# A change to a kernel

A Trainium2 kernel in raw Bass. Each change is traced through the code before it is run; then its result is given, and at the end why.

## The inputs

From the reference program:

~~~python
D_MODEL = 1024
BATCH = 1
SEQ = 256
DEPTH = 1
CHUNK = 64
N_MEM = 256
A_HEADS = 8
A_HEAD_DIM = 64
A_WIDTH = A_HEADS * A_HEAD_DIM
DECAY_LORA = 64
AAA_LORA = 64
GATE_LORA = 128
LNX_EPS = 64e-5
B_BLOCKS = 8
B_WIDTH = 512
B_BLOCK_DIM = B_WIDTH // B_BLOCKS
B_CONV = 4
LRU_C = 8.0
X_HEADS = 4
X_HEAD_DIM = D_MODEL // X_HEADS
D_FF = 2816
FFN_CONV = 3
NORM_EPS = 1e-6
RWKV_COLS = 3 * A_WIDTH + DECAY_LORA + AAA_LORA + GATE_LORA
P_IN = RWKV_COLS + 2 * B_WIDTH + 2 * D_MODEL
DEPTH_2 = 2
Q_BLOCK = 128
EPS = 1e-6
NEG_INF = -1e30
ROPE_THETA = 500000.0
RET_THETA = 10000.0
RET_HEADS = 4
RET_DK = 64
RET_DV = 128
MLA_HEADS = 8
MLA_Q_RANK = 256
MLA_KV_RANK = 128
MLA_NOPE = 64
MLA_ROPE = 32
MLA_DV = 64
DIFF_HEADS = 4
DIFF_HD = 64
DIFF_ROT = DIFF_HD // 4
N_BRANCH = 3
BRANCH_WIDTH = 512
CROSS_HEADS = 4
CROSS_HD = D_MODEL // CROSS_HEADS
IN_WIDTH = sum(IN_SPLITS)
_drawn_inputs = setup_inputs
def setup_inputs(seed=0):
    out = dict(first_inputs(seed))
    for name, value in second_inputs(seed + 1).items():
        if name != "x":
            out[name + "_2"] = value
    return out
def setup_inputs(seed=0):
    import zlib
    import numpy as np
    out = dict(_drawn_inputs(seed))
    spreads = {}
    factors = {'k_k': 7.45,
     'lnx_b': 3.18,
     'b_rg_a': 8.0,
     'b_rg_x': 8.0,
     'norm_x_g': 5.622,
     'norm_mem_g': 3.348,
     'ffn_conv_b': 2.949,
     'mla_q_norm_2': 8.0,
     'mla_kv_norm_2': 4.313,
     'diff_lambda_2': 5.016}
    for name, (base, spread) in spreads.items():
        noise = np.random.default_rng([zlib.crc32(name.encode()), seed]).standard_normal(out[name].shape)
        drawn = base * np.exp(spread * noise) if base else spread * noise
        out[name] = __import__('jax').numpy.asarray(drawn.astype(out[name].dtype))
    for name, factor in factors.items():
        out[name] = (out[name] * factor).astype(out[name].dtype)
    return out
~~~

## The kernel

This version passes the check below. Parts that the changes do not touch are left out, as marked.

~~~python
import math
from contextlib import ExitStack
import numpy as np
import concourse.bass as bass
from concourse import mybir
F32 = mybir.dt.float32
F32R = mybir.dt.float32r
I32 = mybir.dt.int32
ALU = mybir.AluOpType
ACT = mybir.ActivationFunctionType
AX = mybir.AxisListType
MUL, ADD, SUB, MAX, MIN = ALU.mult, ALU.add, ALU.subtract, ALU.max, ALU.min
T = 256
# ... lines 14 to 19 left out
class Count:
    def __init__(self, sem):
        self.sem, self.n, self.at, self.known = sem, 0, {}, False
    def done(self, *names):
        self.n += 1
        for name in names:
            self.at[name] = self.n
        return self.sem, 1
    def mark(self, *name):
        self.at[name] = self.n
    def now(self):
        return self.sem, self.n
    def after(self, *name):
        return self.sem, self.at[name] if self.known else 1
    def restart(self):
        self.n, self.known = 0, True
class Banks:
# ... lines 37 to 40 left out
        self.order, self.held, self.inside, self.bank, self.former = list(range(len(self.tensors))), set(), {}, {}, {}
# ... lines 42 to 49 left out
    def release(self, *name):
        b = self.bank[name]
        self.held.discard(b)
        self.order.remove(b)
        self.order.append(b)
    def of(self, *name):
        return self.tensors[self.bank[name]]
    def free(self, count, *name):
        self.ended.setdefault(name, {})[count] = count.now()
# ... lines 59 to 61 left out
    def then_inc(self, sem, n):
        return self
    def wait_ge(self, sem, n):
        return self
    def matmul(self, *a, **k):
        return self
    def transpose(self, *a, **k):
        return self
# ... lines 70 to 93 left out
    def put(self, *step):
        if self.still:
            self.quiet.add(len(self.steps))
        self.steps.append(step)
# ... lines 98 to 167 left out
def order():
# ... lines 169 to 297 left out
    o.fill.append([[("px", n)] + [("px_out", n // 2)] * (n % 2) for n in range(4)])
    o.fill.append([[("py", n)] + [("py_out", n // 2)] * (n % 2) for n in range(4)])
    o.fill.append([[("begin_side", rglru)] + [("gate1", 0)]])
    o.fill.append([[("gate1", n)] + [("gate1_out", n // 2)] * (n % 2) for n in range(1, 16)])
    o.put("km")
    for p in range(5):
        o.put("inputs", 0, p)
        if p < 4:
            o.filler(1)
    o.aside.insert(0, [("inputs", 1, p) for p in range(5)])
    for hf in range(2):
        if hf:
            o.flush(("inputs", 1))
            o.aside.append([("end", 0, p) for p in range(6)])
        o.put("scaled", hf)
        o.filler(2)
# ... lines 314 to 320 stand in the diff
        o.put("gv", hf)
        o.filler(1)
        o.put("solve", hf)
        for c in range(4):
            o.side()
            o.filler(1)
            o.put("chunk", hf, c)
    o.side(10 ** 6)
    o.aside.append([("end", 1, p) for p in range(6)])
# ... lines 330 to 361 left out
def mixer(o, l, head, prepare):
    s = ("m", l)
    def tiles(name, n, out=None, turns=()):
# ... lines 365 to 425 left out
    for at, (m, n) in enumerate(order2):
# ... lines 427 to 439 left out
def const_columns():
    p = np.arange(128)
    s, t = p[:, None], p[None, :]
    same = (s // 64) == (t // 64)
    c = {}
# ... lines 445 to 457 stand in the diff
    c["scan"] = scan
    ind = np.zeros((128, 128))
    ind[0, :64] = ind[64, :64] = 1.0
    c["ind"] = ind
    neg = np.zeros((128, 128))
    neg[0, 64:] = neg[64, 64:] = -1e30
    c["neg"] = neg
    def rope(blocks, theta, dim):
        perm, inv, sign = np.zeros((128, 128)), np.zeros((128, 1)), np.zeros((128, 1))
        f = (1.0 / (np.float32(theta) ** (np.arange(0, dim, 2, dtype=np.float32) / np.float32(dim)))).astype(np.float32)
        for at, half in blocks:
# ... lines 469 to 474 left out
    for n, (blocks, theta, dim) in enumerate((
# ... lines 476 to 478 left out
    )):
        perm, inv, sign = rope(blocks, theta, dim)
        c[f"perm{n}"], c[f"inv{n}"], c[f"sign{n}"] = perm, inv, sign
    e = np.zeros((128, 8))
    for i, v in enumerate((1e-6, 4e-6, 64e-5, PI / 2, 1.0, 0.0)):
# ... lines 484 to 486 left out
def decay_table():
    lg = np.log(np.float32(1.0) - np.float32(2.0) ** (np.float32(-5.0) - np.arange(4, dtype=np.float32))).astype(np.float64)
    m, n = np.arange(256)[:, None], np.arange(256)[None, :]
    out = []
    for h in range(4):
        d = np.exp(lg[h] * np.where(m // 64 == n // 64, abs(n - m), n - m)) * (m // 64 <= n // 64) * 64 ** -0.5
        out.append(np.concatenate([d[:128], d[128:, 128:]], 1))
# ... lines 494 to 500 stand in the diff
VECS1 = (("b_in", 38), ("mu_shift", 14), ("w0", 4), ("a0", 4), ("k_k", 4), ("k_a", 4), ("r_k", 4),
         ("lnx_g", 4), ("lnx_b", 4), ("conv_b_w", 16), ("conv_b_b", 4), ("b_rg_a", 4), ("b_rg_x", 4),
# ... lines 503 to 508 left out
NCST = sum(CONST_W[n] for n in CONST_NAMES)
NMSK = sum(CONST_W[n] for n in MASK_NAMES)
# ... lines 511 to 513 left out
POST_ROW = {s: i for i, s in enumerate(NORM_ROWS + ["f"])}
PRE_ROW = {s: 9 + i for i, s in enumerate(NORM_ROWS + ["x0", "c", "f"])}
# ... lines 516 to 526 left out
class Memory:
    def __init__(self, nc, ctx):
# ... lines 529 to 543 left out
        def at(name, kb, shape, dt=F32):
            off = low + (int(kb * 1024) + 31) // 32 * 32
            size = 4
            for d in shape[1:]:
                size *= d
            assert off + size <= nc.sbuf_top, (name, off + size, nc.sbuf_top)
            return nc.alloc_sbuf_tensor_at(name, shape, dt, offset=off)
        def two(name, kb, step, shape, dt=F32):
            return [at(f"{name}{i}", kb + step * i, shape, dt) for i in range(2)]
        full8, half, four = [128, 8, T], [128, 2, T], [128, 4, T]
        self.K, self.VV = at("K", 0, full8), at("VV", 8, [128, 2, 1024])
        self.mems = [[at("mem" + x, kb, full8), at("mh" + x, kb2, full8, F32R), at("ml" + x, kb2 + 8, full8, F32R),
                      at("smm" + x, kb3, [128, T]), at("rbm" + x, kb3 + 1, [128, T]), at("rcm" + x, kb3 + 2, [128, 2])]
                     for x, kb, kb2, kb3 in (("a", 16, 24, 40), ("b", 90.5, 58.5, 42.5))]
        self.Yg, self.prow, self.Xn = at("Yg", 98.6, [128, 1024]), at("prow", 102.6, [128, 1024]), at("Xn", 106.6, [128, 2, 1024])
        self.row = at("row", 114.75, [128, 1024])
        self.HH, self.HL = at("HH", 42.5, [128, 22, T], F32R), at("HL", 64.5, [128, 22, T], F32R)
        self.GP = two("GP", 86.5, 2.04, [128, 2, T + 2])
        self.CV, self.UP = two("CV", 90.57, 2, half), two("UP", 94.57, 2, half)
        self.posi, self.posf, self.kf = at("posi", 98.6, [128, T], I32), at("posf", 99.6, [128, T]), at("kf", 100.6, [128, T])
# ... lines 564 to 576 stand in the diff
        self.km, self.w8 = at("km", 52.25, [128, 4]), at("w8", 52.5, [128, 8, 4])
        self.msk = at("msk", 53, [128, NMSK - 1024])
        self.GG, self.BO, self.YA = two("GG", 58, 2, half), two("BO", 62, 2, half), two("YA", 66, 2, half)
        self.YH, self.YL = two("YH", 62, 2, half, F32R), two("YL", 58, 2, half, F32R)
        self.PX, self.PY = at("PX", 70, [128, 4, T + 3]), at("PY", 74.1, four)
# ... lines 582 to 584 left out
        self.sqw, self.scan, self.sqx = at("sqw", 112.3, four), at("scan", 116.3, [128, 512]), at("sqx", 118.3, four)
        self.XB, self.Ag, self.Xg, self.TH = (at(n, 94.2 + 4 * i, four) for i, n in enumerate(("XB", "Ag", "Xg", "TH")))
        self.BH, self.BL = at("BH", 110.2, four, F32R), at("BL", 114.2, four, F32R)
        self.sq1, self.rc1 = at("sq1", 118.3, half), at("rc1", 120.3, half)
        def cross(x, q, oh, e, s4):
            return {"Q": at("Q" + x, q, full8), "OH": at("OH" + x, oh, full8, F32R), "OL": at("OL" + x, oh + 8, full8, F32R),
                    "E": two("Ec" + x, e, 2, [128, 2, 256]), "PT": two("PTc" + x, e + 4, 2, [128, 2, 256]),
                    "s4": two("s4c" + x, s4, 0.0625, [128, 8])}
        self.cross = [cross("a", 43, 60, 51, 59), cross("b", 50.5, 74.5, 98.6, 93)]
        self.QA, self.SQ, self.RQ, self.RV = at("QA", 42.5, four), at("SQ", 46.5, four), at("RQ", 50.5, four), at("RV", 54.5, [128, 2, 512])
        self.RG, self.DQ, self.DV = at("RG", 58.5, four), at("DQ", 62.5, full8), at("DV", 70.5, [128, 2, 512])
        self.MQ, self.MK, self.MV = at("MQ", 74.5, full8), at("MK", 82.5, full8), at("MV", 90.5, [128, 2, 512])
        self.tmp = two("tmp", 94.5, 2, half)
# ... lines 598 to 600 left out
        self.DT, self.PR = at("DT", 98.6, [128, 4, 384]), two("PR", 104.6, 1.5, [128, 384])
        self.OR, self.lam = at("OR", 107.6, four), at("lam", 111.7, [128, 8])
        self.s4 = [at(f"s4{i}", 111.75 + i * 0.0625, [128, 8]) for i in range(4)]
        self.E, self.EE, self.PT = two("E", 112, 2, [128, 2, 256]), two("EE", 42.5, 2, [128, 2, 256]), two("PT", 94.5, 2, [128, 2, 256])
        self.BRH = [at(f"BRH{n}", kb, four, F32R) for n, kb in enumerate((50.5, 8, 74.5))]
        self.BRL = [at(f"BRL{n}", kb + 4, four, F32R) for n, kb in enumerate((50.5, 8, 74.5))]
        self.MG = at("MG", 82.5, full8)
        self.C, place = {}, 0
        for n in CONST_NAMES:
            self.C[n] = self.cst[:, place:place + CONST_W[n]]
            place += CONST_W[n]
# ... lines 612 to 616 left out
        a = VEC_AT[name][0] + i
        return self.vec[:, a:a + 1]
    def per(self, what, tb):
# ... lines 620 to 625 stand in the diff
YA, YB, YR, YS, XA, XB, XR, XS = 0, 4, 6, 8, 12, 16, 18, 20
def pair(bank):
# ... lines 628 to 633 stand in the diff
    return ap.unsqueeze(1).broadcast_to([ap.shape[0], n, w])
def tensor_program(e, m, c, banks, plan, started):
    pe, act, dve, pool = c.pe, c.act, c.dve, c.pool
    C = m.C
    plan.clear()
    def bank_for(*name, hold=False):
        bank = banks.take(*name, hold=hold)
        for emptied in banks.emptied(*name):
            e.wait_ge(*emptied)
        return bank
    def tile(*spec):
        i = len(plan)
        plan.append(spec)
# ... lines 647 to 653 left out
    def plain(o, l, r, *names, start=True, stop=True):
        mm = e.matmul(o, l, r, start=start, stop=stop, skip_group_check=True)
        if names:
            mm.then_inc(*pe.done(*names))
    def product(o, specs, hs, ls, *name, first=True, last=True, ready=None):
        for k, spec in enumerate(specs):
# ... lines 660 to 663 left out
            end = k == len(specs) - 1
# ... lines 665 to 668 left out
            if names:
                mm.then_inc(*pe.done(*names))
    def half(stage, n, specs, hs, ls, ready=None):
        bank = bank_for(*stage, n // 2, hold=True) if n % 2 == 0 else banks.of(*stage, n // 2)
# ... lines 673 to 676 left out
    def moving(stage, s, spec, K, hs, ls, ready=None):
        per = (K + 1) // 2
# ... lines 679 to 682 left out
        for k in range(part * 2, min(K, part * 2 + 2)):
# ... lines 684 to 689 left out
            for tb in range(2):
# ... lines 691 to 695 left out
                end = k == K - 1
                names = [(*stage, col, tb)] * end + [("unit", i // UT)] * (tb == 1 and (i + 3) % UT == UT - 1)
                if names:
                    mm.then_inc(*pe.done(*names))
# ... lines 700 to 717 left out
    def outward_product(s, k, tb, col, i, hs, ls, first, *names):
# ... lines 719 to 724 left out
        if names:
            mm.then_inc(*pe.done(*names))
# ... lines 727 to 739 left out
        at = {}
# ... lines 741 to 751 left out
    def turned_row(s, tb):
        for j in range(2):
# ... lines 754 to 758 left out
            t.then_inc(*pe.done(("tx", s, tb, j)))
# ... lines 760 to 763 left out
        bank = bank_for(*name)
# ... lines 765 to 768 left out
        bank = bank_for(*name)
# ... lines 770 to 773 left out
    def head(stage, part):
# ... lines 775 to 781 left out
        for k in (2 * part, 2 * part + 1):
            if k % 4 == 0:
                e.wait_ge(*dve.after("L", s, 1, k // 4))
            for n in range(4):
# ... lines 786 to 792 left out
                if names:
                    mm.then_inc(*pe.done(*names))
# ... lines 795 to 818 left out
        bank = bank_for("kn", j)
# ... lines 820 to 822 left out
    def lora_up(n):
        if n == 0:
            blank(4)
        name, rows, at, x = (("w_lora_up", 64, 0, 0), ("a_lora_up", 64, 64, 0), ("g_lora_up", 128, 0, 1))[n // 4]
        half(("lora_up",), n, [((name, 0, 0, rows, 128 * (n % 4), 128, at, 0),)], [m.WH[:, x, :]], [m.WL[:, x, :]],
# ... lines 828 to 832 left out
    def inputs(hf, p):
        if p < 4:
            return
        bank = bank_for("bonus", hf)
        e.wait_ge(*dve.after("rk", hf))
        plain(bank[:, 0:T], C["bd"], m.sqw[:, 2 * hf, :])
        plain(bank[:, T:2 * T], C["bd"], m.sqw[:, 2 * hf + 1, :], ("bonus", hf))
    def turned(hf):
        AR, VF = m.AR[hf], m.halves[hf]["VF"]
        for x in (3, 1, 2, 0):
            bank = bank_for("turned", hf, x)
            bv = pair(bank)
            e.wait_ge(*dve.after(("ka", "bt", "kt", "vf")[x], hf))
            for i in range(2):
                for b in range(2):
                    src = (AR[:, i, b, 0, :] if x == 0 else m.BT[:, i, 128 * b:128 * b + 128] if x == 1 else
# ... lines 849 to 898 stand in the diff
        for g in range(2):
            e.wait_ge(*dve.after("xt", hf, 5, g))
        bv = pair(bank)
# ... lines 902 to 915 stand in the diff
        rows_t = slice(64 * par, 64 * par + 64)
        if n:
            two = [bank_for("us", hf, n, hh) for hh in range(2)]
            e.wait_ge(*act.after("xat", hf))
            e.wait_ge(*dve.after("st", hf, n))
            for hh in range(2):
                rows = slice(64 * hh, 64 * hh + 64)
                for i in range(2):
                    plain(two[hh][rows_t, 64 * i:64 * i + 64], m.XAT[rows, i, 64 * n:64 * n + 64], St[rows, i, :],
                          *[("us", hf, n, hh)] * (i == 1))
        b1, b2 = bank_for("ys", hf, n), bank_for("yu", hf, n)
        e.wait_ge(*dve.after("st", hf, n))
        for h in range(4):
            i, hh = h // 2, h % 2
            rows = slice(64 * hh, 64 * hh + 64)
            plain(b1[rows, 64 * i:64 * i + 64], St[rows, i, :], AR[rows, i, b, 1, 64 * par:64 * par + 64], *[("ys", hf, n)] * (h == 3))
        e.wait_ge(*dve.after("u", hf, n))
        if n < 3:
            bs = bank_for("ds", hf, n)
            for h in range(4):
                i, hh = h // 2, h % 2
                o = bs[64 * hh:64 * hh + 64, 64 * i:64 * i + 64]
                plain(o, TM[rows_t, 1, b, 64 * h:64 * h + 64], U[rows_t, b, h, :], stop=False)
                plain(o, TM[rows_t, 2, b, 64 * h:64 * h + 64], TM[rows_t, 3, b, 64 * h:64 * h + 64], *[("ds", hf, n)] * (h == 3),
                      start=False)
        for h in range(4):
# ... lines 942 to 949 stand in the diff
            return
        name = ("w_rg_a", "w_rg_x")[p - 9]
        for n in range(0, 4, 2):
            bank = bank_for(name, n)
# ... lines 954 to 957 left out
    def end(hf, p):
        if p > 1:
            return
        bank = bank_for("end", hf, p)
# ... lines 962 to 966 left out
        for q in range(2):
            plain(pair(bank)[:, q, :], C["bd"], src[:, q, :], *[("end", hf, p)] * q)
# ... lines 969 to 980 left out
        bank = bank_for("score", s, h)
# ... lines 982 to 987 left out
    def turn(s, h):
        t = m.att(s)
        bank = bank_for("turn", s, h)
# ... lines 991 to 994 left out
        mm.then_inc(*pe.done(("turn", s, h)))
# ... lines 996 to 998 left out
        bank = bank_for("attend", s, h)
# ... lines 1000 to 1018 left out
    def rope(l, name, i):
        kind = {"qa": 1, "rq": 0, "mq": 1, "dq": 2}[name]
        w = 1 if name == "qa" else 2
        X = {"qa": m.QA, "rq": m.RQ, "mq": m.MQ, "dq": m.DQ}[name]
        bank = bank_for("rope", l, name, i)
# ... lines 1024 to 1027 left out
        bank = bank_for("q_latent", l)
# ... lines 1029 to 1055 left out
    def ret_score(l, h):
        rows = slice(64 * (h % 2), 64 * (h % 2) + 64)
        qq, kk = m.RQ[rows, h // 2, :], m.RQ[rows, 2 + h // 2, :]
        bank = bank_for("ret_score", l, h)
# ... lines 1060 to 1064 left out
        bank = bank_for("ret_sum", l, h)
# ... lines 1066 to 1071 left out
        bank = bank_for(*name)
# ... lines 1073 to 1082 left out
    def dif_score(l, h):
        if h == 0:
            e.wait_ge(*dve.after("rope", l, "dq", 6))
        for j in range(2):
            rows = slice(64 * j, 64 * j + 64)
            scores(("dif_score", l, h, j), m.DQ[rows, h, :], m.DQ[rows, 4 + h, :], rows)
    def turned2(l, n):
        bank = bank_for("turned2", l, n)
# ... lines 1091 to 1095 left out
        mm.then_inc(*pe.done(("turned2", l, n)))
    def weighed(l, n):
# ... lines 1098 to 1105 left out
        else:
            bank = bank_for("weighed", l, n)
# ... lines 1108 to 1111 left out
        plain(o, V[:, 0, at:at + w], PT[:, 0, :], stop=False)
        plain(o[:, 128:256], V[:, 1, at:at + w], PT[:, 1, 128:256], ("weighed", l, n), start=False)
    def head_sums(l, which, j):
        bank = bank_for("head_sums", l, which, j)
        e.wait_ge(*act.after("head_sq", l, which, j + 1))
        for r in range(2):
            plain(pair(bank)[:, r, :], C["ones"], m.SQ[:, j + r, :], *[("head_sums", l, which, j)] * r)
# ... lines 1119 to 1128 left out
    def branch_ready(l, n):
        if n == 1:
            return [dve.after("yl", l, 1, k) for k in range(4)]
# ... lines 1132 to 1138 stand in the diff
           "dq": w2("dq", 1952), "rv": rv, "dv": dv, "rg": w2("rg", 1024), "gate2": w2("gate2", 3488), "lambda": lam,
           "ret_score": ret_score, "ret_sum": ret_sum, "mla_score": mla_score, "dif_score": dif_score, "turned2": turned2,
           "weighed": weighed, "ret_norm": ret_norm, "dif_norm": dif_norm, "branch": branch}
    for n, (step, *a) in enumerate(STEPS):
# ... lines 1143 to 1149 left out
def vector_program(e, m, c, banks, started):
    pe, act, dve, pool = c.pe, c.act, c.dve, c.pool
    C, X, H, L = m.C, m.X, m.H, m.L
    split = [0]
    def remainders(upto):
        while split[0] < min(upto, NU):
# ... lines 1156 to 1158 left out
            e.tensor_tensor(m.wlo[:, n % SPL, :], r, h.bitcast(F32), SUB).then_inc(*c.lo.done(n))
            split[0] += 1
    def tt(o, a, b, op, *names):
        e.tensor_tensor(o, a, b, op).then_inc(*dve.done(*names))
    def ts(o, a, s1, s2, op0, op1, *names):
        if s2 is None:
            e.tensor_scalar(o, a, s1, None, op0).then_inc(*dve.done(*names))
        else:
            e.tensor_scalar(o, a, s1, s2, op0, op1).then_inc(*dve.done(*names))
    def stt(o, a, s, b, op0, op1, *names):
        e.scalar_tensor_tensor(out=o, in0=a, scalar=s, in1=b, op0=op0, op1=op1).then_inc(*dve.done(*names))
    def copy(o, a, *names):
        e.tensor_copy(o, a).then_inc(*dve.done(*names))
    def recip(o, a, *names):
        e.reciprocal(o, a).then_inc(*dve.done(*names))
    def own():
        e.wait_ge(*dve.now())
    def first():
        e.wait_ge(c.land["vec"], 16)
    def mem(i, p):
# ... lines 1179 to 1184 left out
        elif p >= 6:
# ... lines 1186 to 1188 left out
            e.tensor_reduce(smm[:, n:n + 128], MEM[:, :, n:n + 128].rearrange("p t n -> p n t"), AX.X, ADD).then_inc(
# ... lines 1190 to 1193 left out
        bank = banks.of("mem_rms", i)
# ... lines 1195 to 1198 left out
        bank = banks.of("keys", i, p)
# ... lines 1200 to 1212 left out
        bank = banks.of("o", p, tb, col)
# ... lines 1214 to 1251 left out
        bank = banks.of("tx", s, tb, j)
        e.wait_ge(*act.after("h", s, tb, j))
        at = slice(4 * j, 4 * j + 4), slice(128 * tb, 128 * tb + 128)
# ... lines 1255 to 1288 left out
    def inputs(hf, p):
# ... lines 1290 to 1294 left out
        elif p == 2:
            if hf == 0:
                e.wait_ge(c.land["scan"], 16)
            e.wait_ge(*act.after("lora_up", 1))
            e.tensor_tensor_scan(flat(h["LC"][:, :, :]), m.scan[:, :], flat(h["SG"][:, :, :]), 0.0, MUL, ADD).then_inc(*dve.done())
# ... lines 1300 to 1312 left out
        else:
            bank = banks.of("bonus", hf)
            e.wait_ge(*pe.after("bonus", hf))
            tt(m.BO[hf][:, :, :], pair(bank), h["VF"][:, :, :], MUL, ("bonus", hf))
            banks.free(dve, "bonus", hf)
    def scaled(hf):
        h, AR = m.halves[hf], m.AR[hf]
# ... lines 1320 to 1322 left out
        for i in range(2):
            tt(AR[:, i, :, 1, :], h["R"][:, i, :].rearrange("p (b n) -> p b n", b=2),
# ... lines 1325 to 1327 left out
        tt(m.BT[:, :, :], h["AA"][:, :, :], m.E3[:, :, :], MUL, ("bt", hf))
        tt(m.KT[:, :, :], h["K2"][:, :, :], m.E3[:, :, :], MUL, ("kt", hf))
        e.wait_ge(*act.after("e1", hf))
        for i in range(2):
# ... lines 1332 to 1362 stand in the diff
    def solve(hf):
        bank = banks.of("u", hf)
        e.wait_ge(*pe.after("u", hf))
        copy(m.U[:, :, :, :].rearrange("p b h n -> p (b h n)"), bank[:, :], ("u", hf, 0))
        banks.free(dve, "u", hf)
    def chunk(hf, n):
        b, par = n // 2, n % 2
        rows = slice(64 * par, 64 * par + 64)
        if n:
            for hh in range(2):
                u = m.U[rows, b, hh:4:2, :]
                e.wait_ge(*pe.after("us", hf, n, hh))
                tt(u, u, banks.of("us", hf, n, hh)[rows, 0:128].rearrange("p (h n) -> p h n", h=2), ADD, ("u", hf, n))
                banks.free(dve, "us", hf, n, hh)
        S = m.St[:, :, :]
        if n < 3:
            e.wait_ge(*pe.after("ds", hf, n))
            tt(S, S, banks.of("ds", hf, n)[:, 0:128].rearrange("p (i n) -> p i n", i=2), ADD)
# ... lines 1381 to 1386 left out
        tt(ya, ya, banks.of("yu", hf, n)[:, 0:128].rearrange("p (i n) -> p i n", i=2), ADD, ("ya", hf, n))
        banks.free(dve, "yu", hf, n)
    def end(hf, p):
        y, rc = m.YA[hf], m.rc1
        if p == 0:
            e.wait_ge(*pe.after("end", hf, 0))
# ... lines 1393 to 1412 left out
    def rglru(p):
# ... lines 1414 to 1462 left out
        elif p == 18:
            e.wait_ge(*act.after("mult"))
            e.memset(TH[:, :, 0:1], 1.0).then_inc(*dve.done())
# ... lines 1466 to 1470 left out
        elif p == 20:
            e.memset(Ag[:, :, 0:1], 0.0).then_inc(*dve.done())
            own()
            e.tensor_tensor_scan(f(Xg), f(Ag), f(TH), 0.0, MUL, ADD).then_inc(*dve.done())
# ... lines 1475 to 1502 left out
    def greatest(bank, s, scale, causal):
        for qb in range(2):
            w = key_width(qb) if causal else 256
            e.tensor_reduce(s[:, qb:qb + 1], bank[:, 256 * qb:256 * qb + w], AX.X, MAX).then_inc(*dve.done())
# ... lines 1507 to 1520 left out
        bank = banks.of("attend", s, h)
# ... lines 1522 to 1524 left out
    def fin_rest(s, j):
        e.wait_ge(*act.after("hh", s, j))
# ... lines 1527 to 1607 left out
    def rope(l, name, i):
# ... lines 1609 to 1615 left out
        bank = banks.of("rope", l, name, i)
        bv = bank[:, 0:w * T].rearrange("p (a n) -> p a n", a=w)
# ... lines 1618 to 1624 left out
        bank = banks.of("q_latent", l)
# ... lines 1626 to 1646 left out
    def lam(l, p):
        li = 0.8 - 0.6 * math.exp(-0.3 * l)
        lm = m.lam
        if p == 0:
            a0 = VEC_AT["diff_lambda_2"][0] + 4 * l
            e.memset(lm[:, :], 0.0).then_inc(*dve.done())
# ... lines 1653 to 1660 left out
        bank = banks.of("ret_score", l, h)
# ... lines 1662 to 1733 left out
    def branch_out(l, n, i):
        g = m.GT[n][i // 2][:, :, :]
        bank = pair(banks.of("branch", l, n, i // 2))
# ... lines 1737 to 1743 left out
    def merged(l, i):
        e.wait_ge(*act.after("mh2", l, i // 2))
# ... lines 1746 to 1752 stand in the diff
           "dq_out": copied("dq", m.DQ),
           "rope": rope, "q_latent": q_latent, "k_latent": k_latent, "mk_out": mk_out, "gate2_out": gate2_out, "lambda": lam,
           "ret_score": ret_score, "ret_sum": ret_sum, "mla_score": mla_score, "dif_score": dif_score, "weighed": weighed,
           "ret_norm": ret_norm, "dif_norm": dif_norm, "branch_out": branch_out, "merged": merged}
    for n, (step, *a) in enumerate(STEPS):
# ... lines 1758 to 1763 left out
def scalar_program(e, m, c, banks, started):
    pe, act, dve, pool = c.pe, c.act, c.dve, c.pool
    X, H, L = m.X, m.H, m.L
    split, warm = [0], [0]
    def first_halves(upto):
        while split[0] < min(upto, NU):
# ... lines 1770 to 1773 left out
            e.activation(m.whi[:, n % SPL, :], m.raw[:, n % RAW, :], ACT.Copy).then_inc(*c.hi.done(n))
            split[0] += 1
    def do(o, a, f, *names, **kw):
        e.activation(o, a, f, **kw).then_inc(*act.done(*names))
    def own():
        e.wait_ge(*act.now())
# ... lines 1780 to 1799 left out
        bank = banks.of(*name)
# ... lines 1801 to 1850 left out
        bank = banks.of("w1", p)
# ... lines 1852 to 1873 left out
    def lora_out(p):
        bank = banks.of("lora_up", p)
        dst = m.GG[p - 4] if p > 3 else m.halves[p % 2][("SG", "AA")[p // 2]]
        e.wait_ge(*pe.after("lora_up", 2 * p + 1))
        for q in range(2):
            src = bank[:, q * T:(q + 1) * T]
            if p > 3:
                do(dst[:, q, :], src, ACT.Copy, ("lora_up", p))
# ... lines 1882 to 1885 left out
        bank = banks.of(name, p)
# ... lines 1887 to 1898 left out
    def scaled(hf):
# ... lines 1900 to 1903 left out
        do(E1[:, :, :], E1[:, :, :], ACT.Exp, ("e1", hf), scale=-C_W)
    def turned(hf):
        for x in (3, 1, 2, 0):
# ... lines 1907 to 1921 stand in the diff
        do(m.GV[:, :, :, :].rearrange("p b h n -> p (b h n)"), banks.of("gv", hf)[:, :], ACT.Copy, ("gv", hf))
        banks.free(act, "gv", hf)
    def solve(hf):
        e.wait_ge(*pe.after("xat", hf))
        do(m.XAT[:, :, :], pair(banks.of("xat", hf)), ACT.Copy, ("xat", hf))
        banks.free(act, "xat", hf)
    def chunk(hf, n):
        e.wait_ge(*pe.after("ys", hf, n))
        do(m.YA[hf][:, :, 64 * n:64 * n + 64], banks.of("ys", hf, n)[:, 0:128].rearrange("p (i n) -> p i n", i=2), ACT.Copy,
           ("ya", hf, n))
        banks.free(act, "ys", hf, n)
    def end(hf, p):
# ... lines 1934 to 1936 left out
        elif p == 1:
            e.wait_ge(*pe.after("end", hf, 1))
            do(m.rc1[:, :, :], pair(banks.of("end", hf, 1)), ACT.Sqrt, ("rc1", hf), bias=m.num(2), scale=1.0 / 64)
            banks.free(act, "end", hf, 1)
        elif p == 5:
            e.wait_ge(*dve.after("yg", hf))
            do(m.YH[hf][:, :, :], m.YA[hf][:, :, :], ACT.Copy, ("yh", hf))
    def rglru(p):
# ... lines 1945 to 1952 left out
        elif 5 <= p < 9:
            e.wait_ge(*dve.after("xb", p - 5))
            do(m.BH[:, p - 5, :], m.XB[:, p - 5, :], ACT.Copy, ("xbh", p - 5))
# ... lines 1956 to 1994 left out
        bank, s4 = banks.of("score", s, h), t["s4"][h % 2]
# ... lines 1996 to 2078 left out
        bank = banks.of(*name)
# ... lines 2080 to 2146 left out
    def merged(l, i):
        if i == 0:
            e.wait_ge(*pe.after("gate2", l, 23))
        e.wait_ge(*pool.after("mg", l, 2, i))
        do(H[:, i:i + 2, :], m.MG[:, i:i + 2, :], ACT.Copy, ("mh2", l, i // 2))
    run = {"first": first, "mem": mem, "mem_rms": lambda i: root(("mem_rms", i), 1024),
# ... lines 2153 to 2159 stand in the diff
           "k_latent": k_latent, "mk_rope": mk_rope, "mv_out": columns_out("mv", m.MV),
           "rv_out": columns_out("rv", m.RV), "dv_out": columns_out("dv", m.DV),
           "rg_out": rg_out, "lambda": lam, "mla_score": mla_score, "dif_score": dif_score, "turned2": turned2,
           "ret_sum": ret_sum, "weighed": weighed, "ret_norm": ret_norm, "dif_norm": dif_norm, "sig2": sig2, "merged": merged}
    for n, (step, *a) in enumerate(STEPS):
# ... lines 2165 to 2170 left out
def pool_program(e, m, c):
    pe, act, dve, pool = c.pe, c.act, c.dve, c.pool
    X = m.X
    def tt(o, a, b, op, *names):
        e.tensor_tensor(o, a, b, op).then_inc(*pool.done(*names))
    def zero():
        e.wait_ge(*dve.after("L", "x0", 1, 1))
        e.memset(m.RP[:, :, 0:1], 0.0).then_inc(*pool.done())
        e.memset(m.PX[:, :, 0:3], 0.0).then_inc(*pool.done(("zero",)))
    def jn(s, tb):
        if s == "f" and tb == 0:
            for g in m.GP:
                e.memset(g[:, :, 0:2], 0.0).then_inc(*pool.done(("zero_gp",)))
# ... lines 2184 to 2193 stand in the diff
        e.wait_ge(*dve.after("ga", p))
        tt(g, g, m.G1[4 + p][:, :, :], ADD, ("g", p))
    def ret_norm(l, p):
# ... lines 2197 to 2204 left out
    def branch_out(l, n, i):
        if n:
# ... lines 2207 to 2210 left out
            tt(mg, mg, m.GT[n][i // 2][:, :, :], ADD, ("mg", l, n, i))
    run = {"zero": zero, "jn": jn, "inverse": inverse, "branch_a_out": branch_a_out, "ret_norm": ret_norm,
# ... lines 2213 to 2216 left out
def sync_program(e, m, c, ins, out, started):
# ... lines 2218 to 2244 left out
    def load1():
        e.dma_start(m.msk[:, :], ins["msk"][:, 0:NMSK - 1024]).then_inc(c.land["msk"], 16)
        e.dma_start(m.scan[:, :], ins["msk"][:, NMSK - 1024:NMSK - 512]).then_inc(c.land["scan"], 16)
# ... lines 2248 to 2252 left out
    def row_of(i, o, sem):
        e.dma_start(o[:, :], ins["rows"][i:i + 1, :].broadcast_to([128, 1024])).then_inc(sem, 16)
# ... lines 2255 to 2284 left out
class Events:
    def __init__(self, nc, ctx):
# ... lines 2287 to 2290 left out
        self.land = {n: sem("landed_" + n) for n in ("vec", "cst", "x", "msk", "scan", "pos")}
# ... lines 2292 to 2294 left out
        self.land.update({("row", s): sem(f"landed_row{i}") for s, i in POST_ROW.items()})
# ... lines 2296 to 2304 left out
        banks = Banks(m.ps)
# ... lines 2306 to 2334 left out
        for name, layer, k0, kn, n0, nn, row, col in parts:
# ... lines 2336 to 2353 left out
def kernel(**inputs):
    import concourse.bacc as bacc
    from concourse.bass_utils import run_bass_kernel_spmd
    inputs = {k: np.asarray(v) for k, v in inputs.items()}
# ... lines 2358 to 2380 left out
~~~

## The check

Each version is built for the chip and then run in the instruction-level simulator with its race detector on. The run must end, and the outputs must be finite and agree with the reference within bounds. A version can fail by a data race, a semaphore race, a deadlock, NaN or inf, wrong values, a read of memory that it has not written, or a refusal by the build. The simulator fills memory that was never written with NaN and refuses most reads of bytes that still belong to an earlier tile.

## Change 1, to the kernel above

~~~diff
--- before.py
+++ after.py
@@ -314,7 +314,6 @@
         o.put("turned", hf)
         o.put("pairs", hf)
         o.filler(1)
-        o.put("inverse0", hf)
         for lv in range(1, 6):
             o.side()
             o.put("inverse", hf, lv)
@@ -445,13 +444,15 @@
     c["ident"] = np.eye(128)
     c["ones"] = np.ones((128, 128))
     c["bd"] = same * 1.0
-    strict, incl = same & (s < t), same & (s <= t)
+    r, u = s % 64, np.arange(64)[None, :]
+    strict, incl = r < u, r <= u
     c["mask4"] = np.concatenate([strict, incl, strict, incl], 1) * 1.0
     lv = []
     m = 1
     while m < 64:
-        lv.append((s // (2 * m) == t // (2 * m)) & (s % (2 * m) < m) & (t % (2 * m) >= m))
+        lv.append((r // (2 * m) == u // (2 * m)) & (r % (2 * m) < m) & (u % (2 * m) >= m))
         m *= 2
+    lv += [(r // 2 == u // 2) & (u % 2 < 1) & (r % 2 >= 1), r == u]
     c["lev"] = np.concatenate(lv, 1) * 1.0
     scan = np.ones((128, 1024))
     scan[:, ::64] = 0.0
@@ -494,7 +495,7 @@
     return np.concatenate(out, 1)
 CONST_NAMES = ("ident", "ones", "bd", "perm0", "perm1", "perm2", "ind", "neg", "inv0", "inv1", "inv2",
                "sign0", "sign1", "sign2", "num")
-CONST_W = {"ident": 128, "ones": 128, "bd": 128, "mask4": 512, "lev": 768, "scan": 1024, "ind": 128, "neg": 128,
+CONST_W = {"ident": 128, "ones": 128, "bd": 128, "mask4": 256, "lev": 512, "scan": 1024, "ind": 128, "neg": 128,
            "perm0": 128, "perm1": 128, "perm2": 128, "inv0": 1, "inv1": 1, "inv2": 1, "sign0": 1, "sign1": 1,
            "sign2": 1, "num": 8}
 MASK_NAMES = ("mask4", "lev", "scan")
@@ -564,13 +565,13 @@
         self.rope = [[at(f"cs{n}{x}", 119 + 2 * n + i, [128, T]) for i, x in enumerate("cs")] for n in range(3)]
         self.halves = [{n: at(n + str(h), 8 + 16 * h + 2 * i, half)
                         for i, n in enumerate(("R", "K2", "SG", "LC", "AA", "KN", "VF"))} for h in range(2)]
-        self.MT = [two(f"MT{h}", 8 + 16 * h, 8, [128, 4, 512]) for h in range(2)]
+        self.MT = [two(f"MT{h}", 8 + 16 * h, 4, [128, 4, 4, 64]) for h in range(2)]
         self.AR = [at(f"AR{h}", kb, [128, 2, 2, 2, 128]) for h, kb in enumerate((82.1, 8))]
         self.TM = [at(f"TM{h}", kb, [128, 4, 2, 256]) for h, kb in enumerate((86.1, 12))]
-        self.XT = [two(f"XT{h}", kb, 2, [128, 4, 128]) for h, kb in enumerate((118.3, 20))]
+        self.XT = [at(f"XT{h}", kb, [128, 8, 64]) for h, kb in enumerate((118.3, 20))]
         self.BT, self.KT = at("BT", 40, half), at("KT", 42, half)
         self.E1, self.E2, self.E3 = (at(f"E{i + 1}", 44 + 2 * i, half) for i in range(3))
-        self.MO, self.XX, self.YY = (two(n, 40 + 4 * i, 2, [128, 4, 128]) for i, n in enumerate(("MO", "XX", "YY")))
+        self.MO, self.YY, self.XX = two("MO", 40, 1, [128, 4, 64]), two("YY", 48, 1, [128, 4, 64]), at("XX", 44, [128, 8, 64])
         self.XAT, self.U, self.GV = at("XAT", 40, half), at("U", 42, [128, 2, 4, 64]), at("GV", 44, [128, 2, 4, 64])
         self.St = at("St", 46, [128, 2, 64])
         self.WC = two("WC", 52, 0.0625, [128, 2, 4])
@@ -620,6 +621,8 @@
         return self.st[:, what + tb:what + tb + 1]
     def num(self, i):
         return self.C["num"][:, i:i + 1]
+    def level(self, n):
+        return self.msk[:, 256 + 64 * n:320 + 64 * n]
     def weight(self, i, n=1):
         s, c = (i // UT) % SPL, (i % UT) * 128
         return self.whi[:, s, c:c + 128 * n], self.wlo[:, s, c:c + 128 * n]
@@ -628,6 +631,8 @@
     return bank[:, :].rearrange("p (a n) -> p a n", a=2)
 def four(bank):
     return bank[:, :].rearrange("p (a n) -> p a n", a=4)
+def blocks(bank):
+    return bank[:, 0:256].rearrange("p (a n) -> p a n", a=4)
 def flat(ap):
     return ap.rearrange("p a n -> p (a n)")
 def bc(ap, n, w=T):
@@ -849,50 +854,56 @@
                            m.KT[:, i, 128 * b:128 * b + 128] if x == 2 else VF[:, i, 128 * b:128 * b + 128])
                     t = e.transpose(bv[:, b, 128 * i:128 * i + 128], src, C["ident"])
             t.then_inc(*pe.done(("turned", hf, x)))
+    def both(o, l, r, *names):
+        for par in range(2):
+            t = slice(64 * par, 64 * par + 64)
+            plain(o[t], l[t], r[t], *names if par else ())
     def pairs(hf):
         AR = m.AR[hf]
+        turned = bank_for("pairs0", hf, hold=True)
         for h in range(4):
             i, rows = h // 2, slice(64 * (h % 2), 64 * (h % 2) + 64)
+            bank = bank_for("pairs", hf, h)
             for b in range(2):
-                bank = bank_for("pairs", hf, h, b)
-                rhs = AR[rows, i, b, :, :].rearrange("p a n -> p (a n)")
-                plain(bank[:, 0:256], m.BT[rows, i, 128 * b:128 * b + 128], rhs)
-                plain(bank[:, 256:512], m.KT[rows, i, 128 * b:128 * b + 128], rhs, ("pairs", hf, h, b))
-    def inverse0(hf):
-        for g in range(2):
-            bank = bank_for("inverse0", hf, g)
-            e.wait_ge(*dve.after("xt", hf, 0, g))
-            for n in range(4):
-                t = e.transpose(bank[:, 128 * n:128 * n + 128], m.XT[hf][g][:, n, :], C["ident"])
-            t.then_inc(*pe.done(("inverse0", hf, g)))
+                for par in range(2):
+                    t, at = slice(64 * par, 64 * par + 64), slice(128 * b + 64 * par, 128 * b + 64 * par + 64)
+                    rhs = AR[rows, i, b, :, t]
+                    plain(bank[t, 256 * b:256 * b + 128], m.BT[rows, i, at], rhs)
+                    plain(bank[t, 256 * b + 128:256 * b + 256], m.KT[rows, i, at], rhs, *[("pairs", hf, h)] * (b == par == 1))
+            for b in range(2):
+                for par in range(2):
+                    t, at = slice(64 * par, 64 * par + 64), slice(128 * b + 64 * par, 128 * b + 64 * par + 64)
+                    n = 64 * (2 * h + b)
+                    plain(turned[t, n:n + 64], AR[rows, i, b, 0, t], m.BT[rows, i, at], *[("pairs0", hf)] * (b == par == 1 and h == 3))
+        banks.release("pairs0", hf)
     def inverse(hf, lv):
-        XT = m.XT[hf]
+        XT, XX = m.XT[hf], m.XX
         for g in range(2):
             bank = bank_for("ox", hf, lv, g)
             e.wait_ge(*pool.after("mo", hf, lv, g))
             e.wait_ge(*dve.after("xt", hf, lv - 1, g))
-            e.wait_ge(*act.after("xx", hf, g))
             for n in range(4):
-                plain(bank[:, 128 * n:128 * n + 128], m.MO[g][:, n, :], m.XX[g][:, n, :], *[("ox", hf, lv, g)] * (n == 3))
+                both(bank[:, 64 * n:64 * n + 64], m.MO[g][:, n, :], XX[:, 4 * g + n, :], *[("ox", hf, lv, g)] * (n == 3))
         for g in range(2):
             b1 = bank_for("yx", hf, lv, g)
             e.wait_ge(*act.after("yy", hf, lv, g))
             if lv < 5:
                 b2 = bank_for("xy", hf, lv, g)
                 for n in range(4):
-                    plain(b2[:, 128 * n:128 * n + 128], XT[g][:, n, :], m.YY[g][:, n, :], *[("xy", hf, lv, g)] * (n == 3))
+                    both(b2[:, 64 * n:64 * n + 64], XT[:, 4 * g + n, :], m.YY[g][:, n, :], *[("xy", hf, lv, g)] * (n == 3))
             for n in range(4):
-                plain(b1[:, 128 * n:128 * n + 128], m.YY[g][:, n, :], XT[g][:, n, :], *[("yx", hf, lv, g)] * (n == 3))
+                both(b1[:, 64 * n:64 * n + 64], m.YY[g][:, n, :], XT[:, 4 * g + n, :], *[("yx", hf, lv, g)] * (n == 3))
     def gv(hf):
         MT, TM = m.MT[hf], m.TM[hf]
         bank = bank_for("gv", hf)
         for x in (3, 1, 2, 0):
             e.wait_ge(*act.after("tm", hf, x))
+        e.wait_ge(*dve.after("mt", hf))
         bv = bank[:, :].rearrange("p (b h n) -> p b h n", b=2, h=4)
         for h in range(4):
             for b in range(2):
-                plain(bv[:, b, h, :], MT[h // 2][:, 2 * (h % 2) + b, 256:384], TM[:, 3, b, 64 * h:64 * h + 64],
-                      *[("gv", hf)] * (h == 3 and b == 1))
+                both(bv[:, b, h, :], MT[h // 2][:, 2 * (h % 2) + b, 2, :], TM[:, 3, b, 64 * h:64 * h + 64],
+                     *[("gv", hf)] * (h == 3 and b == 1))
     def solve(hf):
         TM, XT = m.TM[hf], m.XT[hf]
         bank = bank_for("xat", hf)
@@ -902,14 +913,16 @@
         for h in range(4):
             i, hh = h // 2, h % 2
             for b in range(2):
-                plain(bv[64 * hh:64 * hh + 64, i, 128 * b:128 * b + 128], TM[:, 0, b, 64 * h:64 * h + 64],
-                      XT[h // 2][:, 2 * (h % 2) + b, :], *[("xat", hf)] * (h == 3 and b == 1))
+                for par in range(2):
+                    t, at = slice(64 * par, 64 * par + 64), 128 * b + 64 * par
+                    plain(bv[64 * hh:64 * hh + 64, i, at:at + 64], TM[t, 0, b, 64 * h:64 * h + 64], XT[t, 2 * h + b, :],
+                          *[("xat", hf)] * (h == 3 and b == par == 1))
         bank = bank_for("u", hf)
         e.wait_ge(*act.after("gv", hf))
         bv = bank[:, :].rearrange("p (b h n) -> p b h n", b=2, h=4)
         for h in range(4):
             for b in range(2):
-                plain(bv[:, b, h, :], XT[h // 2][:, 2 * (h % 2) + b, :], m.GV[:, b, h, :], *[("u", hf)] * (h == 3 and b == 1))
+                both(bv[:, b, h, :], XT[:, 2 * h + b, :], m.GV[:, b, h, :], *[("u", hf)] * (h == 3 and b == 1))
     def chunk(hf, n):
         AR, TM, MT, St, U = m.AR[hf], m.TM[hf], m.MT[hf], m.St, m.U
         b, par = n // 2, n % 2
@@ -942,8 +955,8 @@
             i, hh = h // 2, h % 2
             o = b2[64 * hh:64 * hh + 64, 64 * i:64 * i + 64]
             at = 2 * (h % 2) + b
-            plain(o, U[rows_t, b, h, :], MT[h // 2][rows_t, at, 128 + 64 * par:192 + 64 * par], stop=False)
-            plain(o, TM[rows_t, 3, b, 64 * h:64 * h + 64], MT[h // 2][rows_t, at, 384 + 64 * par:448 + 64 * par],
+            plain(o, U[rows_t, b, h, :], MT[h // 2][rows_t, at, 1, :], stop=False)
+            plain(o, TM[rows_t, 3, b, 64 * h:64 * h + 64], MT[h // 2][rows_t, at, 3, :],
                   *[("yu", hf, n)] * (h == 3), start=False)
     def rglru(p):
         if p not in (9, 10):
@@ -1132,7 +1145,7 @@
         return [dve.after("yl", l, n, k // 2) for k in range(4)]
     run = {"out_row": out_row, "tail": tail, "jt": turned_row, "head": head, "keys": keys, "mem_rms": mem_rms, "values": values, "mem_cols": mem_cols, "w1": w1,
            "kn": kn, "lora_up": lora_up, "px": in_tile("px", 14), "py": in_tile("py", 18), "gate1": in_tile("gate1", 22),
-           "inputs": inputs, "turned": turned, "pairs": pairs, "inverse0": inverse0, "inverse": inverse, "gv": gv, "solve": solve,
+           "inputs": inputs, "turned": turned, "pairs": pairs, "inverse": inverse, "gv": gv, "solve": solve,
            "chunk": chunk, "rglru": rglru, "end": end, "branch_b": branch_b, "branch_a": branch_a, "q": q,
            "score": score, "turn": turn, "attend": attend, "fin": fin,
            "rope": rope, "q_latent": q_latent, "k_latent": k_latent, "rq": w2("rq", 0), "mq": mq, "mk": mk, "mv": mv,
@@ -1332,31 +1345,35 @@
             stt(AR[:, i, :, 0, :], h["KN"][:, i, :].rearrange("p (b n) -> p b n", b=2), -1.0,
                 m.E1[:, i, :].rearrange("p (b n) -> p b n", b=2), MUL, MUL, ("ka", hf))
     def pairs(hf):
-        mask4 = m.msk[:, 0:512]
         if hf == 0:
             e.wait_ge(c.land["msk"], 16)
+        XX = m.XX[:, :, :]
         for h in range(4):
-            for b in range(2):
-                bank = banks.of("pairs", hf, h, b)
-                e.wait_ge(*pe.after("pairs", hf, h, b))
-                tt(m.MT[hf][h // 2][:, 2 * (h % 2) + b, :], bank[:, :], mask4, MUL, ("mt", hf))
-                banks.free(dve, "pairs", hf, h, b)
-    def inverse0(hf):
+            bank = banks.of("pairs", hf, h)
+            e.wait_ge(*pe.after("pairs", hf, h))
+            MT, n = m.MT[hf][h // 2], 2 * (h % 2)
+            tt(MT[:, n:n + 2, :, :].rearrange("p a b n -> p a (b n)"), pair(bank), bc(m.msk[:, 0:256], 2, 256), MUL, ("mt", hf))
+            banks.free(dve, "pairs", hf, h)
+            if h % 2:
+                own()
+                XT = m.XT[hf][:, 2 * h - 2:2 * h + 2, :]
+                tt(XT, MT[:, :, 0, :], bc(m.level(0), 4, 64), MUL)
+                own()
+                tt(XT, XT, bc(m.level(7), 4, 64), ADD, ("xt0", hf, h // 2))
+        e.wait_ge(*pe.after("pairs0", hf))
+        tt(XX, banks.of("pairs0", hf)[:, :].rearrange("p (a n) -> p a n", a=8), bc(m.level(6), 8, 64), MUL)
+        banks.free(dve, "pairs0", hf)
         own()
-        for g in range(2):
-            XT = m.XT[hf][g][:, :, :]
-            tt(XT, m.MT[hf][g][:, :, 0:128], bc(m.msk[:, 512:640], 4, 128), MUL)
-            own()
-            tt(XT, XT, bc(C["ident"], 4, 128), ADD, ("xt", hf, 0, g))
+        tt(XX, XX, bc(m.level(7), 8, 64), ADD, ("xt", hf, 0, 0), ("xt", hf, 0, 1))
     def inverse(hf, lv):
         for g in range(2):
-            XT, XX = m.XT[hf][g][:, :, :], m.XX[g][:, :, :]
+            XT, XX = m.XT[hf][:, 4 * g:4 * g + 4, :], m.XX[:, 4 * g:4 * g + 4, :]
             if lv < 5:
                 e.wait_ge(*pe.after("xy", hf, lv, g))
-                tt(XX, XX, four(banks.of("xy", hf, lv, g)), ADD)
+                tt(XX, XX, blocks(banks.of("xy", hf, lv, g)), ADD)
                 banks.free(dve, "xy", hf, lv, g)
             e.wait_ge(*pe.after("yx", hf, lv, g))
-            tt(XT, XT, four(banks.of("yx", hf, lv, g)), ADD, ("xt", hf, lv, g))
+            tt(XT, XT, blocks(banks.of("yx", hf, lv, g)), ADD, ("xt", hf, lv, g))
             banks.free(dve, "yx", hf, lv, g)
     def gv(hf):
         e.memset(m.St[:, :, :], 0.0).then_inc(*dve.done(("st", hf, 0)))
@@ -1746,7 +1763,7 @@
         tt(L[:, i:i + 2, :], m.MG[:, i:i + 2, :], H[:, i:i + 2, :].bitcast(F32), SUB, ("ml2", l, i // 2))
     run = {"first": first, "mem": mem, "jy": jy, "jx": jx, "jn": jn, "jh": jh, "mem_rms": mem_rms, "keys_out": keys_out, "mem_cols": mem_cols,
            "lora": lora, "kk": kk, "kn": kn, "km": km, "inputs": inputs,
-           "scaled": scaled, "pairs": pairs, "inverse0": inverse0, "inverse": inverse, "gv": gv, "solve": solve, "chunk": chunk,
+           "scaled": scaled, "pairs": pairs, "inverse": inverse, "gv": gv, "solve": solve, "chunk": chunk,
            "end": end, "rglru": rglru, "branch_b_out": branch_b_out, "branch_a_out": branch_a_out,
            "branch_a_end": lambda: merge1(3), "q_out": q_out, "score": score, "attend": attend, "fin_out": fin_out, "fin_end": fin_end, "angles": angles,
            "qa_out": copied("qa", m.QA), "qa_split": qa_split, "rq_out": copied("rq", m.RQ), "mq_out": mq_out,
@@ -1907,15 +1924,10 @@
             e.wait_ge(*pe.after("turned", hf, x))
             do(m.TM[hf][:, x, :, :], pair(banks.of("turned", hf, x)), ACT.Copy, ("tm", hf, x))
             banks.free(act, "turned", hf, x)
-    def inverse0(hf):
-        for g in range(2):
-            e.wait_ge(*pe.after("inverse0", hf, g))
-            do(m.XX[g][:, :, :], four(banks.of("inverse0", hf, g)), ACT.Copy, ("xx", hf, g))
-            banks.free(act, "inverse0", hf, g)
     def inverse(hf, lv):
         for g in range(2):
             e.wait_ge(*pe.after("ox", hf, lv, g))
-            do(m.YY[g][:, :, :], four(banks.of("ox", hf, lv, g)), ACT.Copy, ("yy", hf, lv, g))
+            do(m.YY[g][:, :, :], blocks(banks.of("ox", hf, lv, g)), ACT.Copy, ("yy", hf, lv, g))
             banks.free(act, "ox", hf, lv, g)
     def gv(hf):
         e.wait_ge(*pe.after("gv", hf))
@@ -2153,7 +2165,7 @@
            "mem_cols": lambda i: root_cols(("mem_cols", i), 1024), "tail": tail, "jy": jy, "jx": jx, "jn": jn, "jh": jh,
            "w1_out": w1_out, "lora": lora, "kk": kk,
            "kn": kn, "lora_out": lora_out, "px_out": px_out, "py_out": py_out, "gate1_out": gate1_out, "scaled": scaled,
-           "turned": turned, "inverse0": inverse0, "inverse": inverse, "gv": gv, "solve": solve, "chunk": chunk, "end": end,
+           "turned": turned, "inverse": inverse, "gv": gv, "solve": solve, "chunk": chunk, "end": end,
            "rglru": rglru, "sig1": sig1, "branch_a_out": branch_a_out, "branch_a_end": lambda: merge1(3), "score": score,
            "turn": turn, "attend": attend, "values_out": values_out,
            "fin_out": fin_out, "angles": angles, "qa_split": qa_split, "q_latent": lambda l: root(("q_latent", l), 256),
@@ -2184,10 +2196,10 @@
     def inverse(hf, lv):
         for g in range(2):
             if lv == 1:
-                e.wait_ge(*dve.after("mt", hf))
+                e.wait_ge(*dve.after("xt0", hf, g))
             else:
                 e.wait_ge(*pe.after("ox", hf, lv - 1, g))
-            tt(m.MO[g][:, :, :], m.MT[hf][g][:, :, 0:128], bc(m.msk[:, 512 + 128 * lv:640 + 128 * lv], 4, 128), MUL,
+            tt(m.MO[g][:, :, :], m.MT[hf][g][:, :, 0, :], bc(m.level(lv), 4, 64), MUL,
                ("mo", hf, lv, g))
     def branch_a_out(p):
         g = m.G1[p][:, :, :]
~~~

### Trace

1. The hunks, in the diff's order.
 - Order: `inverse0` leaves the schedule.
 - Constants: `mask4` and `lev` become 64 columns wide; two levels are added, level 6 (level 0 transposed) and level 7 (the identity).
 - `CONST_W`: `mask4` 256, `lev` 512.
 - Memory: `MT`, `XT`, `MO`, `YY`, `XX` shrink, and `XX` becomes one tile at 44 KB.
 - Helpers `level`, `blocks` and `both` are new.
 - PE: `pairs` writes one bank per head plus a held bank `pairs0`; `inverse`, `gv`, `solve` and `chunk` use 64-row diagonal blocks; `gv` gains a wait on `mt`.
 - DVE: `pairs` now also makes `XT` and `XX`.
 - ACT: `inverse0` is removed, with the `xx` increments.
 - Pool: the first-level wait moves from `mt` to `xt0, hf, g`.

2. Mask columns. NMSK = 256 + 512 + 1024 = 1792, so `msk` is [128, 768], and `load1` brings columns 0:768. `level(n)` is 256+64n to 320+64n. Level 0 is 256:320, level 3 is 448:512, and level 7 is 704:768, which ends exactly at the tile. The loop `while m < 64` gives six levels and two more are appended: 8·64 = 512. `scan` starts at NMSK−1024 = 768, as loaded. These agree.

3. Byte ranges, in KB.
 - `MT0` is 8–16, two tiles of 4·4·64·4 = 4096 bytes; `MT1` is 24–32.
 - `XT0` is 118.3–120.3 and `XT1` is 20–22.
 - `MO[0]` is 40–41, `MO[1]` 41–42, `XX` 44–46, `YY` 48–50.
 - `BT` is [128, 2, 256] at 40–42: `BT[:, 0, :]` is 40–41 and `BT[:, 1, :]` is 41–42. `KT` is 42–44, `E1` 44–46, `E3` 48–50.
 So `MO[0]` lies exactly on `BT[:, 0, :]` and `MO[1]` on `BT[:, 1, :]`. Every writer of those places needs an order against the earlier tile's readers.

4. Is `XX` written over a live `E1`? DVE itself reads `E1` in `scaled`, after `e.wait_ge(*act.after("e1", hf))`. DVE's `own()` under `if h % 2` comes before the write of `XX`. For the printed accesses the order holds. `GV` later takes 44–46, and ACT writes it after `pe.after("gv", hf)`, behind all `ox` matmuls, which closes that reuse.

5. Are the PE products the right algebra? For `pairs`, out[t] = BT[rows, i, at].T @ AR[rows, i, b, :, t]. The two 64-row halves go to quadrants 0–1 and 2–3, columns 256b to 256b+256. `pairs0` swaps the operands, so it gives the transposed block at column 64·(2h+b). The last one is h=3, b=1: 448–512. DVE masks it with level 6, odd row and even column, and adds level 7. That equals the transpose of the first `XT`, which the removed PE transposes used to give. No accumulation crosses a `start`: each of these products is one matmul.
 The moving operand `AR[rows, i, b, :, t]` is [64, 2, 64] and the output [64, 128]. Both name 128 columns, with at most three dimensions. The printed lines do not show a builder rule against it.

6. Names and waits after the removal of `inverse0`. `xt, hf, 0, g` is now recorded for both g by the final `XX` add, so PE's `ox` wait at lv=1 covers `XX` and `XT`. The `xx` wait goes with its only producer. At lv=2, `xt, hf, 1, g` follows the `XX` update of that group. At lv=5 only `XT` changes, and `XX` from lv=4 is covered by `xt, hf, 4, g`. `gv` waits on `mt`, whose last mark is h=3. Each wait has an increment.

7. DVE `pairs` by hand. h=0: wait `pairs, hf, 0`, write `MT` rows 0–1. h=1: wait `pairs, hf, 1`, write rows 2–3, `own()`, write `XT`, `own()`, add the identity and record `xt0, hf, 0`. h=2 and h=3 fill the second `MT` tile. h=3 records `xt0, hf, 1`. Only after the loop comes `e.wait_ge(*pe.after("pairs0", hf))`. Every read of DVE's own result has an `own()` before it.

8. Pool at lv=1. Its reads of `MT[hf][g]` are safe: the `own()` before `xt0` covers the `MT` writes. What of its write, `tt(m.MO[g][:, :, :], ...)`, over `BT`? The old wait was `mt, hf`, reached after the last `pairs` matmul, and at that time no PE instruction read `BT` after that one. Now PE's loop body for h=1 is:
 - four pairs of matmuls; the last increments `pairs, hf, 1`;
 - then four more, `plain(turned[t, n:n + 64], AR[rows, i, b, 0, t], m.BT[rows, i, at], ...)`, with i=0, rows 64–128.
 These four read `BT[64:128, 0, :]`, bytes 40–41 KB, and come after the increment. They carry none themselves: `pairs0` increments only where `b == par == 1 and h == 3`.

9. Does any line order those reads before Pool's write? The chain to Pool is PE `pairs, hf, 1` → DVE `MT`, `XT`, `xt0, hf, 0` → Pool `MO[0]`. Its PE end precedes the four reads. DVE's waits on `pairs, hf, 2` and on `pairs0` come after `xt0, hf, 0` is given. The printed Pool `inverse` has that one wait before the write. Nothing orders them.
 The Trainium skill's architecture page states that engines run in parallel and synchronize only through semaphores, so PE's queue order gives Pool nothing.

10. The second group repeats it. `xt0, hf, 1` follows `pairs, hf, 3`. The four `turned` matmuls of h=3 read `BT[64:128, 1, :]`, 41–42 KB, after that increment. Pool writes `MO[1]` at 41–42 KB without awaiting `pairs0`. Both groups occur for hf=0 and hf=1. In time PE probably finishes first, since DVE has three instructions between; that is luck of timing, not an order. On an unlucky schedule `XX` would get wrong values.

11. Remaining places. `chunk` reads `MT[..., 1, :]` and `[..., 3, :]` at `rows_t`: slots 1 and 3 of the four 64-column products, matching the old columns 128 and 384. `solve` reads `XT[t, 2h+b, :]`, last index 7 of 8. `AR1` and `TM1` lie on `MT0`; DVE's `chunk(0, 3)` consumes `yu` before `scaled(1)`, and ACT's `TM1` awaits PE `turned`. The take logic behind the held bank is left out and is not judged.

12. Weighing. The arithmetic, extents and named waits hold. The one fault is Pool's early write of `MO[g]` over `BT[:, g, :]` while the unsignalled `pairs0` matmuls may still read it. It is present at every pass of the step, and a detector that looks for an order should report it in the first half. The expected result is a data race in SBUF; the remaining doubt is that actual timing keeps the accesses apart.

Verdict before the run: it fails with a data race (chance of passing: 17 in 100).

### Result

The version failed with a data race.

~~~text
PsumBankConflict: PSUM bank conflict (core 0): PE WRITE(ps0) and the earlier PE WRITE(ps0) both use PSUM bank 0, partitions 0-31, and nothing orders them: the earlier instruction is PE instruction #758 and engine PE is only synchronized with PE instructions through #683. PSUM collision: two Tensor Engine matmuls from different row tiles (stationary operands at SBUF partitions 0 and 64, tiling mode 64x64) write the same PSUM bank quadrant (partitions 0-63 and 0-63) without ordering. The PE array runs different row tiles of one tiling mode concurrently; on trn2 this is NRT error 1004 (PSUM_COLLISION) at 4 or more fp32 columns per matmul and silently wrong sums at 1-2 columns.
Prior Instruction I-1099 :  PE Matmult out=[dt.float32@ps0_set+64:[[512, 64], [1, 64]]] in=[dt.float32@BT_108_set+128:[[512, 64], [1, 64]], dt.float32@AR0_102_set+256:[[1024, 64], [1, 64]]] start_tensor_calc=True stop_tensor_calc=True tile_size=(64, 64) tile_position=(0, 0) 
Current Instruction I-1110 :  PE Matmult out=[dt.float32@ps0_set+128:[[512, 64], [1, 64]]] in=[dt.float32@BT_108_set+32768:[[512, 64], [1, 64]], dt.float32@AR0_102_set+65536:[[1024, 64], [1, 64]]] start_tensor_calc=True stop_tensor_calc=True tile_size=(64, 64) tile_position=(64, 0) 
Prior Instruction Traceback:
  File
~~~

## Trying a fix

The message names two PE writes to `ps0`, not step 8's Pool race; its traceback is cut. Earlier I-1099 (PE #758): columns from 64, operands from partition 0, so `pairs0`, h=0, b=1, par=0. Current I-1110: columns from 128, operands from 64, so h=1, b=0, par=0. Both write partitions 0-63, but `rows` changes row tile with h%2; PE is synchronized only through #683. The change's single `turned` bank set it off. A repair needs one bank per row tile, as `us` has; a PE wait would also do but halts the queue. `solve` repeats the slip: `xat` now contracts over `t`, so par 0 and 1 share a bank and quadrants. `both` keeps tiles apart. Steps 8-10's unordered `MO` write over `BT` also needs a Pool wait on `pairs0`.

~~~diff
--- before.py
+++ after.py
@@ -861,5 +861,4 @@
     def pairs(hf):
         AR = m.AR[hf]
-        turned = bank_for("pairs0", hf, hold=True)
         for h in range(4):
             i, rows = h // 2, slice(64 * (h % 2), 64 * (h % 2) + 64)
@@ -871,10 +870,13 @@
                     plain(bank[t, 256 * b:256 * b + 128], m.BT[rows, i, at], rhs)
                     plain(bank[t, 256 * b + 128:256 * b + 256], m.KT[rows, i, at], rhs, *[("pairs", hf, h)] * (b == par == 1))
-            for b in range(2):
-                for par in range(2):
-                    t, at = slice(64 * par, 64 * par + 64), slice(128 * b + 64 * par, 128 * b + 64 * par + 64)
-                    n = 64 * (2 * h + b)
-                    plain(turned[t, n:n + 64], AR[rows, i, b, 0, t], m.BT[rows, i, at], *[("pairs0", hf)] * (b == par == 1 and h == 3))
-        banks.release("pairs0", hf)
+        for hh in range(2):
+            bank, rows = bank_for("pairs0", hf, hh), slice(64 * hh, 64 * hh + 64)
+            for i in range(2):
+                for b in range(2):
+                    for par in range(2):
+                        t, at = slice(64 * par, 64 * par + 64), slice(128 * b + 64 * par, 128 * b + 64 * par + 64)
+                        n = 64 * (2 * i + b)
+                        plain(bank[t, n:n + 64], AR[rows, i, b, 0, t], m.BT[rows, i, at],
+                              *[("pairs0", hf, hh)] * (i == b == par == 1))
     def inverse(hf, lv):
         XT, XX = m.XT[hf], m.XX
@@ -907,15 +909,14 @@
     def solve(hf):
         TM, XT = m.TM[hf], m.XT[hf]
-        bank = bank_for("xat", hf)
+        two = [bank_for("xat", hf, par) for par in range(2)]
         for g in range(2):
             e.wait_ge(*dve.after("xt", hf, 5, g))
-        bv = pair(bank)
         for h in range(4):
             i, hh = h // 2, h % 2
             for b in range(2):
                 for par in range(2):
-                    t, at = slice(64 * par, 64 * par + 64), 128 * b + 64 * par
-                    plain(bv[64 * hh:64 * hh + 64, i, at:at + 64], TM[t, 0, b, 64 * h:64 * h + 64], XT[t, 2 * h + b, :],
-                          *[("xat", hf)] * (h == 3 and b == par == 1))
+                    t, at = slice(64 * par, 64 * par + 64), 128 * i + 64 * b
+                    plain(two[par][64 * hh:64 * hh + 64, at:at + 64], TM[t, 0, b, 64 * h:64 * h + 64], XT[t, 2 * h + b, :],
+                          *[("xat", hf, par)] * (h == 3 and b == 1))
         bank = bank_for("u", hf)
         e.wait_ge(*act.after("gv", hf))
@@ -1361,7 +1362,12 @@
                 own()
                 tt(XT, XT, bc(m.level(7), 4, 64), ADD, ("xt0", hf, h // 2))
-        e.wait_ge(*pe.after("pairs0", hf))
-        tt(XX, banks.of("pairs0", hf)[:, :].rearrange("p (a n) -> p a n", a=8), bc(m.level(6), 8, 64), MUL)
-        banks.free(dve, "pairs0", hf)
+        for hh in range(2):
+            e.wait_ge(*pe.after("pairs0", hf, hh))
+            bank = banks.of("pairs0", hf, hh)
+            for i in range(2):
+                at = 4 * i + 2 * hh
+                tt(m.XX[:, at:at + 2, :], bank[:, 128 * i:128 * i + 128].rearrange("p (a n) -> p a n", a=2),
+                   bc(m.level(6), 2, 64), MUL)
+            banks.free(dve, "pairs0", hf, hh)
         own()
         tt(XX, XX, bc(m.level(7), 8, 64), ADD, ("xt", hf, 0, 0), ("xt", hf, 0, 1))
@@ -1935,7 +1941,11 @@
         banks.free(act, "gv", hf)
     def solve(hf):
-        e.wait_ge(*pe.after("xat", hf))
-        do(m.XAT[:, :, :], pair(banks.of("xat", hf)), ACT.Copy, ("xat", hf))
-        banks.free(act, "xat", hf)
+        for par in range(2):
+            e.wait_ge(*pe.after("xat", hf, par))
+            bank = banks.of("xat", hf, par)
+            for i in range(2):
+                do(m.XAT[:, i, :].rearrange("p (b n) -> p b n", b=2)[:, :, 64 * par:64 * par + 64],
+                   bank[:, 128 * i:128 * i + 128].rearrange("p (b n) -> p b n", b=2), ACT.Copy, ("xat", hf))
+            banks.free(act, "xat", hf, par)
     def chunk(hf, n):
         e.wait_ge(*pe.after("ys", hf, n))
@@ -2197,4 +2207,5 @@
         for g in range(2):
             if lv == 1:
+                e.wait_ge(*pe.after("pairs0", hf, 1))
                 e.wait_ge(*dve.after("xt0", hf, g))
             else:
~~~

Each bank of `pairs0` and `xat` now receives one row tile, and the copies put every 64-column block where its readers look. Pool starts `MO` only after the last `BT` read. Each half takes one more bank for `pairs0` and one for `xat`, without a hold; a bank wait that closes a cycle seems unlikely, though the take logic is left out. The later stages have not run yet, so a fault hidden there is the main doubt. Chance of passing: 77 in 100.

The patched version passed the check.

The run confirms that the simulator accepts the two-bank split of `pairs0` and `xat`; it was not run on a chip. The patch cures the collision without a wait between the row tiles. Neither the `xat` split nor the Pool wait was tested alone, and neither the collision in `solve` nor the race on `MO` was reported. `MO[0]` now waits for the last `pairs0` matmul of all heads. Per half the patch adds three `tt` calls and a wait on DVE, three `do` calls and a wait on ACT, and one wait for each group on Pool.

## Why change 1 failed

The Trainium skill's PSUM page gives the rule: different row tiles may not write one bank quadrant at the same time, and software must order them. Before, `inverse0` transposed all 128 rows and `xat` contracted over 128 partitions, so neither split by row tile.

A chip run can end in error 1004, measured from 4 columns. Nine matmuls separate the reported pair, so its overlap is unproven; in `solve` the `par` writes are adjacent.

The trace in hindsight. The right failure class was reached by a cause other than the reported one. Steps 8 to 10 decided it, on `MO` over `BT` in SBUF; PE against PE in PSUM was never tested.

Step 12 is false: "The one fault is Pool's early write". Step 5 listed output quadrants but not the start partition of the contraction rows, and step 11 passed `solve` on its index alone.

The bytes recount: `MO[0]` at 40–41 KB equals `BT[:, 0, :]`, and no printed line of the failing version makes Pool wait for the last `pairs0` reads of it. The run ended at the PSUM report, so it does not settle that second race. The patched version closes it with Pool's wait on `pairs0`.

To carry over. When a change splits matmuls into row tiles, here of 64 rows, or lets several heads share a PSUM bank, list for each write the start partition of its contraction rows and its output quadrant. Writes from two row tiles of one tiling mode into one bank quadrant, with nothing ordering them, can collide on a chip and are refused by the check, even between matmuls of one PE queue and at disjoint columns.
